# A change to a kernel

A Trainium2 kernel in raw Bass. Each change is traced through the code before it is run; then its result is given, and at the end why.

## The inputs

From the reference program:

~~~python
D_MODEL = 2048
BATCH = 1
SEQ = 512
DEPTH = 2
DEC_BATCH = 8
DEC_SEQ = 4
PAST_LEN = 1024
PAGE_SIZE = 128
N_A_LAYERS = DEPTH // 2
N_B_LAYERS = DEPTH - N_A_LAYERS
D_RNN = (D_MODEL * 5) // 4
LRU_BLOCK = 256
N_LRU_BLOCKS = D_RNN // LRU_BLOCK
CONV_W = 4
LRU_C = 8.0
HEAD_DIM = 128
N_HEADS = D_MODEL // HEAD_DIM
KV_HEADS = 4
GROUP = N_HEADS // KV_HEADS
ATT_WIDTH = N_HEADS * HEAD_DIM
KV_WIDTH = KV_HEADS * HEAD_DIM
Q_BLOCK = 128
LOGIT_BIAS_INIT = -8.0
EPS = 1e-6
kernel_name = "yoco_rglru_stickbreaking_step"
~~~

The reference program's inputs, by name, type and shape:

~~~text
x_prompt: float32 [1, 512, 2048]
x_sample: float32 [8, 4, 2048]
cache_k: float32 [80, 128, 4, 128]
cache_v: float32 [80, 128, 4, 128]
state_conv: float32 [8, 1, 3, 2560]
state_h: float32 [8, 1, 2560]
page_table: int32 [8, 8]
g_pre: float32 [2, 2048]
g_post: float32 [2, 2048]
a_w_in: float32 [1, 2048, 5120]
a_conv_w: float32 [1, 4, 2560]
a_conv_b: float32 [1, 2560]
a_w_r: float32 [1, 10, 256, 256]
a_b_r: float32 [1, 2560]
a_w_i: float32 [1, 10, 256, 256]
a_b_i: float32 [1, 2560]
a_lambda: float32 [1, 2560]
a_w_out: float32 [1, 2560, 2048]
kv_norm: float32 [2048]
w_k: float32 [2048, 512]
w_v: float32 [2048, 512]
b_w_in: float32 [1, 2048, 4096]
b_logit: float32 [1, 16]
b_w_out: float32 [1, 2048, 2048]
~~~

## The kernel

This version passes the check below. Parts that the changes do not touch are left out, as marked.

~~~python
from contextlib import ExitStack
import concourse.bass as bass
from concourse import mybir
F32 = mybir.dt.float32
F32R = mybir.dt.float32r
I32 = mybir.dt.int32
ALU = mybir.AluOpType
ACT = mybir.ActivationFunctionType
P = 128
D = 2048
KD = D // P
SEQ = 512
NB, NT = 8, 4
NS = NB * NT
TOK = SEQ + NS
HALF = TOK // 2
RNN = 2560
KR = RNN // P
BLK = 256
NBLK = RNN // BLK
CW = 4
SW = CW - 1
LRU_C = 8.0
DH = 128
NH, NKV, GRP = 16, 4, 4
KVW = NKV * DH
PAGE = 128
NPAGE = 8
EPS = 1e-6
SCALE = DH ** -0.5
UT = 8
ROW_CW, ROW_CB, ROW_BR, ROW_BI, ROW_LAM, ROW_SC, ROW_SH = 0, 4, 5, 6, 7, 8, 8 + NB * SW
CROWS = ROW_SH + NB
ST_CP, ST_HP, ST_CS, ST_HS = 0, SW, SW + 1, SW + 1 + NB * SW
SCOLS = ST_HS + NB
# ... lines 36 to 51 left out
        self.eng, self.sem, self.origin, self.local = eng, sem, 0, 0
    def done(self, ins):
        ins.then_inc(self.sem, 1)
        self.local += 1
        self.eng.wait_ge(self.sem, self.origin + self.local)
    def loop(self, i, first, per):
        self.start, self.per = self.origin + self.local, per
        self.origin, self.local = (i - first) * per + self.start, 0
    def leave(self, rounds):
        assert self.local == self.per, self.local
        self.origin, self.local = self.start + rounds * self.per, 0
def build(nc, a, out):
    ctx = ExitStack()
    with ctx:
        def sem(name):
            return ctx.enter_context(nc.semaphore(name))
        base = (nc.sbuf_base + 31) // 32 * 32 if isinstance(nc.sbuf_base, int) else 0
        at = [base]
        def sb(name, shape, dt=F32, offset=None):
            size = 4
            for n in shape[1:]:
                size *= n
            if offset is None:
                offset = at[0]
                at[0] += (size + 31) // 32 * 32
            return nc.alloc_sbuf_tensor_at(name, list(shape), dt, offset=offset), offset
        U, U_AT = sb("U", [P, 40, TOK], F32R)
        Y, Y_AT = sb("Y", [P, KR, TOK])
        raw, _ = sb("raw", [P, 2, UT, P])
        WS, _ = sb("WS", [P, 2, 2, UT, P], F32R)
        GW, GW_AT = sb("GW", [P, 2, 2, BLK])
        GWS, GWS_AT = sb("GWS", [P, 2, 2, 2, BLK], F32R)
        T, T_AT = sb("T", [P, 12, 572])
        RS, _ = sb("RS", [P, TOK])
        CH, _ = sb("CH", [P, KR, CROWS])
        C8, _ = sb("C8", [P, 2, KR])
        SM, _ = sb("SM", [P, 8, KR])
        GN, _ = sb("GN", [P, KD, 5])
        SO, _ = sb("SO", [P, KR, SCOLS])
        IDN, _ = sb("IDN", [P, P])
        ONE, _ = sb("ONE", [P, P])
        TRI, _ = sb("TRI", [P, 2, P], F32R)
        MSK, _ = sb("MSK", [P, 2 * P])
        BIAS, _ = sb("BIAS", [P, NH])
        QS, _ = sb("QS", [P, NH * NS])
        KST, _ = sb("KST", [P, NKV, NS])
        VST, _ = sb("VST", [P, KVW])
        PT, _ = sb("PT", [1, NB * NPAGE], I32)
        KVP, _ = sb("KVP", [P, 4, SEQ], F32R, offset=GWS_AT)
        KPG, _ = sb("KPG", [P, 2, NB, KVW], offset=U_AT)
        VPG, _ = sb("VPG", [P, 2, NB, KVW], offset=U_AT + 2 * NB * KVW * 4)
# ... lines 103 to 111 stand in the diff
        xT = nc.dram_tensor("scratch_x", (KD, P, TOK), F32, kind="Internal").ap()
        x1T = nc.dram_tensor("scratch_x1", (KD, P, TOK), F32, kind="Internal").ap()
        masks = sem("masks")
# ... lines 115 to 172 left out
        d_exp = sem("d_exp")
        d_at = sem("d_at")
        d_pv_b = sem("d_pv_b")
# ... lines 176 to 183 stand in the diff
        unit_done = sem("unit_done")
        strip_out = sem("strip_out")
        ident = sem("ident")
        ones = sem("ones")
        rows_t = sem("rows_t")
        rows_c = sem("rows_c")
        lam_abs = sem("lam_abs")
        x_t = sem("x_t")
        x_out = sem("x_out")
        x_high = sem("x_high")
        x_low = sem("x_low")
        x_sq = sem("x_sq")
        sq_sum = sem("sq_sum")
        x_kept = [sem(f"x_kept{n}") for n in range(4)]
        ms_done = sem("ms_done")
        ms_out = sem("ms_out")
        ms_root = sem("ms_root")
        gw_in = sem("gw_in")
        gw_high = sem("gw_high")
        gw_low = sem("gw_low")
# ... lines 204 to 217 left out
        dve_step = sem("dve_step")
# ... lines 219 to 228 left out
        def d_weights(rows):
            return T[0:rows, 4, 0:SEQ].rearrange("p (b k x) -> p k b x", k=NKV, b=NB)
        def d_bank(b):
# ... lines 232 to 239 stand in the diff
        w_i = a["a_w_i"].rearrange("l g (t p) n -> (l g) p t n", p=P)
        def y_slot(kt, part):
# ... lines 242 to 283 stand in the diff
            with sp.Fori(1, NBLK) as i:
                load_block(i, False)
            def load_pair_b(i):
                for s in range(2):
                    t0 = 0
                    for u, tiles in enumerate(B_TILES):
# ... lines 290 to 295 left out
            def reload(src, kept, o):
                if kept:
                    sp.wait_ge(x1_kept, 16 * KD)
                else:
                    sp.wait_ge(x_kept[o % 4], 16 * (o // 4 + 1))
# ... lines 301 to 369 left out
            for n in range(4):
                sp.wait_ge(yt_out, 4 * n + 4)
                sp.wait_ge(yt_out_s, 4 * n + 4)
                cols = slice(n * SEQ, (n + 1) * SEQ)
# ... lines 374 to 379 left out
        def _(pool):
# ... lines 381 to 384 left out
            pool.memset(ONE[:], 1.0).then_inc(ones, 1)
# ... lines 386 to 396 left out
            def fold(of, m, slot, gain):
                pool.wait_ge(unit_in[slot], of * 8 + 16 * (m // 2 + 1))
                g = GN[:, slot * UT:(slot + 1) * UT, gain:gain + 1].to_broadcast([P, UT, P])
                pool.tensor_tensor(raw[:, slot], raw[:, slot], g, ALU.mult).then_inc(w_fold, 1)
            def add_square(n, par, norm_no, first):
                pool.wait_ge(x_sq, n + 1)
                sq = T[:, 4 + par, 0:TOK]
                if first:
                    if norm_no:
                        pool.wait_ge(ms_done, norm_no)
                    ins = pool.tensor_copy(T[:, 6, 0:TOK], sq)
                else:
                    pool.wait_ge(sq_sum, n)
# ... lines 410 to 426 stand in the diff
                                               (T[:, 10, 0:SEQ], VST[0:NS, bass.ds(k * DH, DH)], v_stored, v_p, v_s))[which]
                pool.dma_start(to[0].rearrange("(t p) k d -> p t k d", p=P)[:, :, bass.ds(k, 1), :]
                               .rearrange("p t o d -> p t (o d)"), tile.rearrange("p (t d) -> p t d", t=4)).then_inc(sem_, 16)
                pool.dma_start(to_s.rearrange("b t k d -> (b t) k d")[:, bass.ds(k, 1), :]
# ... lines 431 to 457 left out
            pool.wait_ge(q_low, NH)
            pool.memset(OA[:], 0.0)
            for b in (6, 7):
# ... lines 461 to 470 stand in the diff
                pe.matmul(psum, w_hi, x_hi, start=first, stop=False)
                pe.matmul(psum, w_hi, x_lo, start=False, stop=False)
                return pe.matmul(psum, w_lo, x_hi, start=False, stop=last)
            def unit(m, slot, s, tiles, hi_of, lo_of, first, last, wait_tile=None, halfway=None):
                pe.wait_ge(w_low, m + 1)
                for c, kt in enumerate(tiles):
                    if halfway is not None and c == 2:
                        halfway()
                    if wait_tile is not None:
                        wait_tile(kt)
                    for h in range(2):
                        cols = slice(h * HALF, (h + 1) * HALF)
                        ins = three_pass(PS[:, s % 2, h, 0:HALF], WS[:, slot, 0, c, :], WS[:, slot, 1, c, :],
                                         U[:, hi_of(kt), cols], U[:, lo_of(kt), cols],
                                         first and c == 0, last and c == len(tiles) - 1)
                ins.then_inc(unit_done, 1)
            def x_hi(kt):
                return kt
# ... lines 489 to 529 stand in the diff
                    pe.wait_ge(ms_out, 1)
                for o in range(2):
                    for g in range(2):
# ... lines 533 to 535 left out
                        for k in range(2):
                            for h in range(2):
                                cols = slice(h * HALF, (h + 1) * HALF)
# ... lines 539 to 545 left out
            def pair_b(i, first):
                for s in range(2):
                    pe.wait_ge(strip_out, i * 2 + (SB0 + s - 1))
                    t0 = 0
                    for u, tiles in enumerate(B_TILES):
                        def wait_tile(kt):
                            pe.wait_ge(y_low, kt + 1)
# ... lines 553 to 560 left out
            for n in range(5):
                if n >= 2:
                    pe.wait_ge(st_out, n - 1)
# ... lines 564 to 570 stand in the diff
                a_ = k * 16 + (4 * g + s)
                q0, j = FIRST_Q[s], 3 - s
                if s == 0:
# ... lines 574 to 579 left out
                three_pass(zs[:, s % 2, q0:SEQ], KVP[:, 0, j * P:(j + 1) * P], KVP[:, 1, j * P:(j + 1) * P],
                           U[:, 32 + 2 * (g % 2), q0:SEQ], U[:, 33 + 2 * (g % 2), q0:SEQ], True, True).then_inc(qk_done, 1)
# ... lines 582 to 609 left out
            def turn_kv(k, which):
                pe.wait_ge(strip_out, k * 10 + (SD0 + which + 1))
                if which == 0:
                    if isinstance(k, int) and k == 0:
                        pe.wait_ge(ms_out, 3)
# ... lines 615 to 620 left out
                pe.transpose(zs[0:NS, 1, 0:P], T[:, 6 + which, SEQ:TOK], IDN[:]).then_inc(kv_t, 1)
            def pair(k, off, att=None, tail=None, turn=False, units=True, first=False):
                for s in range(4):
# ... lines 624 to 633 left out
                    if units:
                        if s % 2 == 0:
                            pe.wait_ge(strip_out, k * 10 + (SD0 + off // 2 + s // 2 - 1))
                        def wait_tile(kt):
                            pe.wait_ge(x1_low, kt + 1)
                        unit(k * 20 + (D0 + off + s), s % 2, s // 2, range(s % 2 * UT, (s % 2 + 1) * UT), x_hi, x_lo,
# ... lines 640 to 646 stand in the diff
                        pv(*tail, 3)
                    if turn and s < 2:
                        turn_kv(k, s)
# ... lines 650 to 702 left out
            def d_step(n, slot, pages, before=None, first=False):
# ... lines 704 to 710 left out
                for b in range(NB):
# ... lines 712 to 714 left out
                    for k in range(NKV):
                        cols = slice(k * P + b * 16, k * P + b * 16 + 16)
# ... lines 717 to 721 left out
            pe.wait_ge(strip_out, SE0)
# ... lines 723 to 738 left out
            def pair_e(i, first):
                for s in range(4):
                    if s % 2 == 0:
                        pe.wait_ge(strip_out, i * 2 + (SE0 + s // 2 - 1))
                    def wait_tile(kt):
                        pe.wait_ge(y2_low, kt + 1)
                    unit(i * 4 + (E0 + s), s % 2, s // 2, range(s % 2 * UT, (s % 2 + 1) * UT), x_hi, x_lo,
                         s % 2 == 0, s % 2 == 1, wait_tile if first and s < 2 else None)
# ... lines 747 to 753 stand in the diff
                pe.wait_ge(y_sum, o + 1)
                if o >= 2:
                    pe.wait_ge(yt_out, o - 1)
                    pe.wait_ge(yt_out_s, o - 1)
                for t in range(4):
                    pe.transpose(Z[:, o % 2, 0, t * P:(t + 1) * P], Y[:, o, t * P:(t + 1) * P], IDN[:])
# ... lines 760 to 768 stand in the diff
                    act.wait_ge(unit_in[slot], n * 16 + 16)
                nc.scalar.activation(WS[:, slot, 0, 0:tiles, :], raw[:, slot, 0:tiles, :], ACT.Copy).then_inc(w_high, 1)
# ... lines 771 to 792 stand in the diff
                    act.wait_ge(y_done, i * 2)
                for j in range(2):
                    nc.scalar.activation(T[:, 8 + j, 0:TOK], T[:, 4 + j, 0:TOK], ACT.Tanh,
                                         scale=C8[:, 1, bass.ds(i * 2 + j, 1)]).then_inc(decay, 1)
                for j in range(2):
                    nc.scalar.activation(T[:, 4 + j, 0:TOK], T[:, 4 + j, 0:TOK], ACT.Exp,
                                         scale=C8[:, 0, bass.ds(i * 2 + j, 1)]).then_inc(decay, 1)
            def chain_root(i):
                for j in range(2):
                    act.wait_ge(q_ready, i * 2 + (j + 1))
                    nc.scalar.activation(T[:, 10 + j, 0:TOK], T[:, 10 + j, 0:TOK], ACT.Sqrt).then_inc(q_root, 1)
            def sigmoid_gate(i, j):
                act.wait_ge(strip_out, i * 4 + (3 + j))
                nc.scalar.activation(T[:, j, SW:SW + TOK], Y[:, bass.ds(i * 2 + j, 1), :].rearrange("p o n -> p (o n)"),
# ... lines 807 to 813 stand in the diff
                    if s == 1:
                        act.wait_ge(gw_in, i * 32 + 32)
                        if not first:
                            act.wait_ge(gates_done, i * 4)
                        nc.scalar.activation(GWS[:, 0], GW[:], ACT.Copy).then_inc(gw_high, 1)
                    if s == 2 and not first:
                        chain_root(i - 1)
                    if s in (3, 5):
                        j = (s - 3) // 2
                        act.wait_ge(xc_ready, i * 2 + (j + 1))
                        nc.scalar.activation(U[:, 32 + 2 * j, :], T[:, 2 + j, 0:TOK], ACT.Copy).then_inc(xc_high, 1)
# ... lines 825 to 829 left out
                for o in range(2):
                    for g in range(2):
                        act.wait_ge(gates_done, i * 4 + (2 * o + g + 1))
                        nc.scalar.activation(
                            T[:, 4 + 2 * g + o, 0:TOK].rearrange("p (a n) -> p a n", a=2), Z[:, g, :, 0:HALF],
                            ACT.Sigmoid, bias=CH[:, bass.ds(i * 2 + o, 1), ROW_BR + g].rearrange("p o -> p o")).then_inc(gates_out, 1)
# ... lines 836 to 838 left out
            def y_split(kt):
                act.wait_ge(y_done, kt + 1)
                if kt == 2:
                    act.wait_ge(unit_done, A_UNITS)
                nc.scalar.activation(U[:, y_slot(kt, 0), :], Y[:, kt, :], ACT.Copy).then_inc(y_high, 1)
            chain_decay(NBLK - 1)
            for kt in range(8):
                y_split(kt)
            high(B0 + 1, 1, (B0 + 1) // 2)
            chain_root(NBLK - 1)
            for kt in range(8, KR):
                y_split(kt)
            def square(n, par, src):
                act.wait_ge(sq_sum, n - 1)
                nc.scalar.activation(T[:, 4 + par, 0:TOK], src, ACT.Square).then_inc(x_sq, 1)
            def pair_b(i, first, last):
                for n in range(6):
                    if not (first and n == 0):
                        high(i * 6 + (B0 + n + 1), (n + 1) % 2, i * 3 + (B0 + n + 1) // 2, B_TILES[(n + 1) % 3],
                             folded=last and n == 5)
                    if n == 4:
                        act.wait_ge(strip_out, i * 2 + (SB0 + 1))
                        square(i * 2 + KD, 0, y_one(Y[:, bass.ds(i * 2, 1), :]))
                act.wait_ge(strip_out, i * 2 + (SB0 + 2))
                square(i * 2 + (KD + 1), 1, y_one(Y[:, bass.ds(i * 2 + 1, 1), :]))
            pair_b(0, True, False)
            with act.Fori(1, KD // 2 - 1) as i:
                pair_b(i, False, False)
            pair_b(KD // 2 - 1, False, True)
            root(1)
            high(D0 + 1, 1, (D0 + 1) // 2, folded=True)
            for o in range(KD):
                act.wait_ge(x1_sum, o + 1)
                nc.scalar.activation(U[:, o, :], Y[:, o, :], ACT.Copy).then_inc(x1_high, 1)
                square(2 * KD + o, o % 2, Y[:, o, :])
            high(D0 + 2, 0, 0, folded=True)
            root(2)
            def exp_logits(k, g, s):
                a_ = k * 16 + (4 * g + s)
                q = slice(FIRST_Q[s], SEQ)
                act.wait_ge(z_out, a_ + 1)
                if not (isinstance(a_, int) and a_ == 0):
                    act.wait_ge(sp_ready, a_)
                steps.done(nc.scalar.activation(T[:, 1, q], T[:, 0, q], ACT.Abs))
                steps.done(nc.scalar.activation(T[:, 1, q], T[:, 1, q], ACT.Exp, scale=-1.0))
                nc.scalar.activation(T[:, 1, q], T[:, 1, q], ACT.Ln, bias=1.0).then_inc(l_ready, 1)
            def exp_arg(k, g, s):
# ... lines 886 to 890 left out
                nc.scalar.activation(T[:, 4, q], T[:, 3, q], ACT.Exp).then_inc(at_exp, 1)
            def at_split(k, g, s):
# ... lines 893 to 897 left out
                nc.scalar.activation(U[:, 38, q], T[:, 4, q], ACT.Copy).then_inc(at_high, 1)
# ... lines 899 to 914 left out
            def pair(k, off, g=None, att=None, tail=None, gate=None, turn=False, units=True, first=False, last=False):
                for s in range(4):
# ... lines 917 to 929 left out
                    before = (*att, s - 1) if att and s else (*tail, 3) if tail and s == 0 else None
# ... lines 931 to 977 left out
            def d_exps(n, rows):
# ... lines 979 to 984 left out
                nc.scalar.activation(T[0:rows, 1, q], T[0:rows, 1, q], ACT.Ln, bias=1.0).then_inc(d_l, 1)
# ... lines 986 to 990 left out
                nc.scalar.activation(KVP[:, 0, :], T[:, 2, q], ACT.Copy).then_inc(d_high, 1)
# ... lines 992 to 994 left out
                nc.scalar.activation(d_weights(rows), d_columns(T[0:rows, 3, q]), ACT.Exp).then_inc(d_exp, 1)
            d_exps(0, NS)
            with act.Fori(1, NPAGE + 1) as n:
                steps.loop(n, 1, 2)
                for b in range(0, NB, 2):
# ... lines 1000 to 1002 left out
                    nc.scalar.activation(KPT[:, b % 4, :], d_bank(b), ACT.Copy).then_inc(kp_even, 1)
# ... lines 1004 to 1006 left out
            for o in range(KD):
                nc.scalar.activation(U[:, o, :], Y[:, o, :], ACT.Copy).then_inc(y2_high, 1)
            def pair_e(i, first, last):
                for s in range(4):
                    if not (first and s == 0) and not (last and s == 3):
                        high(i * 4 + (E0 + s + 1), (s + 1) % 2, i * 2 + (E0 + s + 1) // 2)
                    if s == 3:
                        act.wait_ge(strip_out, i * 2 + (SE0 + 1))
                        square(i * 2 + 3 * KD, 0, y_one(Y[:, bass.ds(i * 2, 1), :]))
                act.wait_ge(strip_out, i * 2 + (SE0 + 2))
                square(i * 2 + (3 * KD + 1), 1, y_one(Y[:, bass.ds(i * 2 + 1, 1), :]))
            pair_e(0, True, False)
            with act.Fori(1, KD // 2 - 1) as i:
                pair_e(i, False, False)
            pair_e(KD // 2 - 1, False, True)
            root(3)
            for o in range(KD):
                act.wait_ge(yt_done, o + 1)
                nc.scalar.activation(YO[:, 0:4, o * P:(o + 1) * P], Z[:, o % 2, 0, :].rearrange("p (t n) -> p t n", t=4),
                                     ACT.Copy).then_inc(yt_out, 1)
        @block.vector
        def _(dve):
            steps = Steps(dve, dve_step)
            V = nc.vector
            def low(m, slot, tiles=UT):
# ... lines 1032 to 1066 stand in the diff
            steps.done(V.reciprocal(s2, s_))
            steps.done(V.tensor_tensor(s_, s2, e, ALU.mult))
            steps.done(V.tensor_tensor(s2, s_, s_, ALU.mult))
            steps.done(V.tensor_scalar(q, s2, 1.0 / 19, None, ALU.mult))
            for n in (17, 15, 13, 11, 9, 7, 5, 3):
                steps.done(V.scalar_tensor_tensor(q, q, 1.0 / n, s2, ALU.add, ALU.mult))
# ... lines 1073 to 1077 left out
            def norm(k):
                ms, y, t = T[:, 7, 0:TOK], T[:, 8, 0:TOK], T[:, 9, 0:TOK]
                dve.wait_ge(ms_done, k + 1)
                V.tensor_scalar(halves(ms), Z[:, 0, :, 0:HALF], 1.0 / D, EPS, ALU.mult, ALU.add).then_inc(ms_out, 1)
                dve.wait_ge(ms_root, k + 1)
                steps.done(V.reciprocal(RS[:], y))
                steps.done(V.tensor_tensor(t, RS[:], RS[:], ALU.mult))
# ... lines 1085 to 1095 stand in the diff
                return CH[:, bass.ds(i * 2 + j, 1), row]
# ... lines 1097 to 1103 stand in the diff
                V.tensor_copy(smp[:, :, 0:SW], CH[:, bass.ds(i * 2 + j, 1), ROW_SC:ROW_SH]
                              .rearrange("p o (b w) -> p (o b) w", w=SW))
                ins = V.tensor_tensor(smp[:, :, SW:SW + NT],
                                      ps[:, 1, SEQ - HALF:HALF].rearrange("p (b t) -> p b t", t=NT),
                                      RS[:, SEQ:TOK].rearrange("p (b t) -> p b t", t=NT), ALU.mult)
                ins.then_inc(strip_out, 1)
                dve.wait_ge(strip_out, i * 4 + (j + 1))
# ... lines 1111 to 1123 left out
            def out_gate(i, j):
                dve.wait_ge(unit_done, i * 8 + (4 + 2 * (j + 1)))
                V.tensor_tensor(halves(y_tile(i, j)), PS[:, j % 2, :, 0:HALF], halves(RS[:]), ALU.mult).then_inc(strip_out, 1)
# ... lines 1127 to 1133 left out
            def one_minus_a2(i):
                dve.wait_ge(decay, i * 4 + 4)
                for j in range(2):
# ... lines 1137 to 1139 left out
                    V.scalar_tensor_tensor(q, q, 1.0, T[:, 8 + j, 0:TOK], ALU.add, ALU.mult).then_inc(q_ready, 1)
            def recur(i, j):
# ... lines 1142 to 1149 left out
                steps.done(V.tensor_tensor(b0, b0, SM[:, 5, 0:NB], ALU.add))
                steps.done(V.tensor_tensor_scan(h, av, b, 0.0, ALU.mult, ALU.add))
                st = SO[:, bass.ds(i * 2 + j, 1), :].rearrange("p o c -> p (o c)")
                V.tensor_copy(st[:, ST_HP:ST_HP + 1], h[:, SEQ - 1:SEQ])
                V.tensor_copy(st[:, ST_HS:SCOLS], h[:, SEQ:TOK].rearrange("p (b t) -> p b t", t=NT)[:, :, NT - 1])
# ... lines 1155 to 1161 stand in the diff
                        gated_input(i - 1)
                    if s == 1:
                        dve.wait_ge(gw_high, i + 1)
                        V.tensor_tensor(GWS[:, 1], GW[:], GWS[:, 0].bitcast(F32), ALU.subtract).then_inc(gw_low, 1)
# ... lines 1166 to 1171 left out
                    if s == 5:
                        for j in range(2):
                            dve.wait_ge(xc_high, i * 2 + (j + 1))
                            V.tensor_tensor(U[:, 33 + 2 * j, :], T[:, 2 + j, 0:TOK], U[:, 32 + 2 * j, :].bitcast(F32),
                                            ALU.subtract).then_inc(xc_low, 1)
# ... lines 1177 to 1276 left out
            def pair(k, off, g=None, att=None, tail=None, gate=None, turn=False, units=True, first=False):
                for s in range(4):
                    before = (*att, s - 1) if att and s else (*tail, 3) if tail and s == 0 else None
# ... lines 1280 to 1450 left out
    arrays, ins = {}, {}
# ... lines 1452 to 1454 left out
        ins[name] = nc.dram_tensor(f"in_{name}_dram", x.shape, _mybir.dt.from_np(x.dtype), kind="ExternalInput").ap()
# ... lines 1456 to 1460 left out
~~~

## The check

Each version is built for the chip and then run in the instruction-level simulator with its race detector on. The run must end, and the outputs must be finite and agree with the reference within bounds. A version can fail by a data race, a semaphore race, a deadlock, NaN or inf, wrong values, a read of memory that it has not written, or a refusal by the build. The simulator fills memory that was never written with NaN and refuses most reads of bytes that still belong to an earlier tile.

## Change 1, to the kernel above

~~~diff
--- before.py
+++ after.py
@@ -103,9 +103,12 @@
         KPT, _ = sb("KPT", [P, 4, KVW], offset=U_AT + 4 * NB * KVW * 4)
         OA, _ = sb("OA", [NKV * GRP * NT, 6, KVW], offset=U_AT + (4 * NB + 4) * KVW * 4)
         YO, _ = sb("YO", [P, 5, D], offset=U_AT)
+        WSX, _ = sb("WSX", [P, 2, 2, UT, P], F32R, offset=U_AT + 32 * TOK * 4)
+        SSQ, _ = sb("SSQ", [P, 4, 5])
+        RT, _ = sb("RT", [P, 5, 5])
         xin, _ = sb("xin", [P, 5, D], offset=Y_AT)
         prow, _ = sb("prow", [CROWS, RNN], offset=GW_AT)
-        grow, _ = sb("grow", [5, D], offset=U_AT + 32 * TOK * 4)
+        grow, _ = sb("grow", [5, D], offset=U_AT + 20 * TOK * 4)
         srow, _ = sb("srow", [SCOLS, RNN], offset=GW_AT)
         PS = ctx.enter_context(nc.psum_tensor("PS", [P, 2, 2, 512], F32))
         Z = ctx.enter_context(nc.psum_tensor("Z", [P, 2, 2, 512], F32))
@@ -176,8 +179,13 @@
         d_sum_b = sem("d_sum_b")
         d_turned = sem("d_turned")
         d_out = sem("d_out")
-        x_in = [sem(f"x_in{t}") for t in range(5)]
+        x_in = [sem(f"x_in{c}") for c in range(4)]
+        x_in_s = sem("x_in_s")
+        gains_in = sem("gains_in")
         rows_in = sem("rows_in")
+        ssq_clear = sem("ssq_clear")
+        ssq_done = sem("ssq_done")
+        diag_ready = sem("diag_ready")
         unit_in = [sem("unit_in0"), sem("unit_in1")]
         w_high = sem("w_high")
         w_low = sem("w_low")
@@ -232,8 +240,8 @@
             return PS[:, b % 4 // 2, b % 2, :]
         def halves(ap):
             return ap.rearrange("p (a n) -> p a n", a=2)
-        def strip_psum(s):
-            return PS[:, s % 2, :, 0:HALF]
+        def z_flat(f):
+            return Z[:, f % 2].rearrange("p a n -> p (a n)")[:, 0:TOK]
         w_in_a = a["a_w_in"].rearrange("l (t p) n -> p (l t) n", p=P)
         w_out_a = a["a_w_out"].rearrange("l (t p) n -> p (l t) n", p=P)
         w_r = a["a_w_r"].rearrange("l g (t p) n -> (l g) p t n", p=P)
@@ -242,42 +250,46 @@
             n = 2 * kt + part
             return 36 + n if n < 4 else n - 4
         FIRST_Q = (2 * P, 2 * P, P, 0)
+        FIRST_SPLITS = (0, 2, 8, 9)
         def y_one(ap):
             return ap.rearrange("p o n -> p (o n)")
         @block.sync
         def _(sp):
-            for t in range(4):
-                sp.dma_start(xin[:, t, :], a["x_prompt"][0, t * P:(t + 1) * P, :]).then_inc(x_in[t], 16)
-            sp.dma_start(xin[0:NS, 4, :], a["x_sample"].rearrange("b t d -> (b t) d")).then_inc(x_in[4], 16)
-            sp.dma_start(grow[0:2, :], a["g_pre"]).then_inc(rows_in, 16)
-            sp.dma_start(grow[2:4, :], a["g_post"]).then_inc(rows_in, 16)
-            sp.dma_start(grow[4:5, :], a["kv_norm"].rearrange("(o n) -> o n", o=1)).then_inc(rows_in, 16)
-            sp.dma_start(prow[0:4, :], a["a_conv_w"][0]).then_inc(rows_in, 16)
-            for row, name in ((ROW_CB, "a_conv_b"), (ROW_BR, "a_b_r"), (ROW_BI, "a_b_i"), (ROW_LAM, "a_lambda")):
-                sp.dma_start(prow[row:row + 1, :], a[name]).then_inc(rows_in, 16)
-            sp.dma_start(prow[ROW_SC:ROW_SH, :], a["state_conv"].rearrange("b l w n -> (b l w) n")).then_inc(rows_in, 16)
-            sp.dma_start(prow[ROW_SH:CROWS, :], a["state_h"].rearrange("b l n -> (b l) n")).then_inc(rows_in, 16)
+            sp.dma_start(grow[0:2, :], a["g_pre"]).then_inc(gains_in, 16)
+            sp.dma_start(grow[2:4, :], a["g_post"]).then_inc(gains_in, 16)
+            sp.dma_start(grow[4:5, :], a["kv_norm"].rearrange("(o n) -> o n", o=1)).then_inc(gains_in, 16)
+            def load_x(c):
+                cols = slice(c * 4 * P, (c + 1) * 4 * P)
+                sp.dma_start(xin[:, 0:4, cols], a["x_prompt"][0].rearrange("(t p) d -> p t d", p=P)[:, :, cols])\
+                    .then_inc(x_in[c], 16)
             def load_unit(m, slot, src, tiles=UT, reused=True):
                 if reused:
                     sp.wait_ge(w_low, m - 1)
                 sp.dma_start(raw[:, slot, 0:tiles, :], src).then_inc(unit_in[slot], 16)
+            def load_gates(i, first):
+                if first:
+                    sp.wait_ge(rows_c, 2)
+                else:
+                    sp.wait_ge(gw_low, i)
+                sp.dma_start(GW[:, 0, :, :], w_r[bass.ds(i, 1)].rearrange("o p t n -> p (o t) n")).then_inc(gw_in, 16)
+                sp.dma_start(GW[:, 1, :, :], w_i[bass.ds(i, 1)].rearrange("o p t n -> p (o t) n")).then_inc(gw_in, 16)
             def load_block(i, first):
                 for s, col in enumerate((0, P, RNN, RNN + P)):
-                    for u in range(2):
-                        load_unit(i * 8 + 2 * s + u, u,
-                                  w_in_a[:, u * UT:(u + 1) * UT, bass.ds(i * BLK + col, P)],
-                                  reused=not first or s > 0)
-                    if s == 0:
-                        if first:
-                            sp.wait_ge(rows_c, 4)
-                        else:
-                            sp.wait_ge(gw_low, i)
-                        sp.dma_start(GW[:, 0, :, :], w_r[bass.ds(i, 1)].rearrange("o p t n -> p (o t) n")).then_inc(gw_in, 16)
-                        sp.dma_start(GW[:, 1, :, :], w_i[bass.ds(i, 1)].rearrange("o p t n -> p (o t) n")).then_inc(gw_in, 16)
-                    if s == 0 and first:
-                        for f in range(KD):
-                            sp.wait_ge(x_out, f + 1)
-                            sp.dma_start(xT[f], T[:, f % 4, 0:TOK]).then_inc(x_kept[f % 4], 16)
+                    if not (first and s < 2):
+                        for u in range(2):
+                            load_unit(i * 8 + 2 * s + u, u, w_in_a[:, u * UT:(u + 1) * UT, bass.ds(i * BLK + col, P)])
+                    if s == (2 if first else 0):
+                        load_gates(i, first)
+            def load_first(u):
+                for s in range(2):
+                    load_unit(2 * u + s, s, w_in_a[:, u * UT:(u + 1) * UT, s * P:(s + 1) * P], reused=u > 0)
+            load_x(0)
+            sp.dma_start(xin[0:NS, 4, :], a["x_sample"].rearrange("b t d -> (b t) d")).then_inc(x_in_s, 16)
+            load_first(0)
+            load_x(1)
+            load_first(1)
+            load_x(2)
+            load_x(3)
             sp.dma_start(BIAS[:], a["b_logit"].to_broadcast([P, NH])).then_inc(bias_in, 16)
             sp.dma_start(PT[:], a["page_table"].rearrange("b n -> (b n)").rearrange("(o n) -> o n", o=1)).then_inc(pt_in, 16)
             load_block(0, True)
@@ -410,17 +422,18 @@
                     ins = pool.tensor_tensor(T[:, 6, 0:TOK], T[:, 6, 0:TOK], sq, ALU.add)
                 ins.then_inc(sq_sum, 1)
             for f in range(KD):
-                add_square(f, f % 2, 0, f == 0)
+                pool.wait_ge(x_out, f + 1)
+                pool.dma_start(xT[f], T[:, f % 4, 0:TOK]).then_inc(x_kept[f % 4], 16)
             for n in range(2):
-                add_square(KD + n, n, 1, n == 0)
+                add_square(n, n, 1, n == 0)
             with pool.Fori(1, KD // 2 - 1) as i:
                 for n in range(2):
-                    add_square(i * 2 + (KD + n), n, 1, False)
+                    add_square(i * 2 + n, n, 1, False)
             for n in range(2):
-                add_square(2 * KD - 2 + n, n, 1, False)
+                add_square(KD - 2 + n, n, 1, False)
                 fold(0, D0 + n, n, G_KV)
             for o in range(KD):
-                add_square(2 * KD + o, o % 2, 2, o == 0)
+                add_square(KD + o, o % 2, 2, o == 0)
             k_p, v_p, k_s, v_s = out[4], out[5], out[8], out[9]
             def store_kv(k, which):
                 tile, small, sem_, to, to_s = ((T[:, 9, 0:SEQ], T[0:NS, 11, 0:DH], k_stored, k_p, k_s),
@@ -461,10 +474,10 @@
                 ins = pool.memset(value_sums(b), 0.0)
             ins.then_inc(d_cleared, 1)
             for n in range(2):
-                add_square(3 * KD + n, n, 3, n == 0)
+                add_square(2 * KD + n, n, 3, n == 0)
             with pool.Fori(1, KD // 2) as i:
                 for n in range(2):
-                    add_square(i * 2 + (3 * KD + n), n, 3, False)
+                    add_square(i * 2 + (2 * KD + n), n, 3, False)
         @block.tensor
         def _(pe):
             def three_pass(psum, w_hi, w_lo, x_hi, x_lo, first, last):
@@ -489,41 +502,60 @@
             def x_lo(kt):
                 return KD + kt
             pe.wait_ge(ident, 1)
-            pe.wait_ge(rows_in, 16 * 10)
+            pe.wait_ge(gains_in, 16 * 3)
+            for t in range(KD):
+                ins = pe.transpose(PS[:, 1, 0, t * 5:(t + 1) * 5], grow[:, t * P:(t + 1) * P], IDN[0:5, 0:5])
+            ins.then_inc(rows_t, 1)
+            pe.wait_ge(rows_in, 16 * 7)
             for t in range(KR):
                 ins = pe.transpose(PS[:, 0, t // 10, (t % 10) * CROWS:(t % 10 + 1) * CROWS],
                                    prow[:, t * P:(t + 1) * P], IDN[0:CROWS, 0:CROWS])
             ins.then_inc(rows_t, 1)
-            for t in range(KD):
-                ins = pe.transpose(PS[:, 1, 0, t * 5:(t + 1) * 5], grow[:, t * P:(t + 1) * P], IDN[0:5, 0:5])
-            ins.then_inc(rows_t, 1)
-            for f in range(KD):
+            def turn_x(f):
                 if f >= 2:
                     pe.wait_ge(x_out, f - 1)
+                if f % 4 == 0:
+                    pe.wait_ge(x_in[f // 4], 16)
                 for t in range(4):
-                    if f == 0:
-                        pe.wait_ge(x_in[t], 16)
                     pe.transpose(Z[:, f % 2, 0, t * P:(t + 1) * P], xin[:, t, f * P:(f + 1) * P], IDN[:])
                 if f == 0:
-                    pe.wait_ge(x_in[4], 16)
+                    pe.wait_ge(x_in_s, 16)
                 pe.transpose(Z[:, f % 2, 1, 0:NS], xin[0:NS, 4, f * P:(f + 1) * P], IDN[0:NS, 0:NS]).then_inc(x_t, 1)
+            def first_tile(kt):
+                pe.wait_ge(x_low, kt + 1)
+                if kt == 0:
+                    pe.wait_ge(w_low, 2)
+                    pe.wait_ge(rows_c, 3)
+                if kt == UT:
+                    pe.wait_ge(w_low, 4)
+                w = WS if kt < UT else WSX
+                for s in range(2):
+                    for h in range(2):
+                        cols = slice(h * HALF, (h + 1) * HALF)
+                        ins = three_pass(PS[:, s, h, 0:HALF], w[:, s, 0, kt % UT, :], w[:, s, 1, kt % UT, :],
+                                         U[:, kt, cols], U[:, KD + kt, cols], kt == 0, kt == KD - 1)
+                    if kt % UT == UT - 1:
+                        ins.then_inc(unit_done, 1)
+            for f in range(KD):
+                turn_x(f)
+                if f >= 2:
+                    first_tile(f - 2)
+            first_tile(KD - 2)
+            pe.wait_ge(ones, 1)
+            pe.wait_ge(diag_ready, 1)
+            for t in range(4):
+                pe.matmul(Z[:, 0, 0, t * P:(t + 1) * P], ONE[:], T[:, 6, t * P:(t + 1) * P], start=True, stop=True)
+            pe.matmul(Z[:, 0, 1, 0:NS], ONE[0:NS, :], T[0:NS, 7, 0:NS], start=True, stop=True).then_inc(ms_done, 1)
+            first_tile(KD - 1)
             def norm_sums(k, acc):
                 for h in range(2):
                     ins = pe.matmul(Z[:, 0, h, 0:HALF], ONE[:], acc[:, h * HALF:(h + 1) * HALF], start=True, stop=True)
                 ins.then_inc(ms_done, 1)
             def block_a(i, first):
-                for s in range(4):
-                    if not (first and s < 2):
-                        pe.wait_ge(strip_out, i * 4 + (s - 1))
+                for s in range(2 if first else 0, 4):
+                    pe.wait_ge(strip_out, i * 4 + (s - 1))
                     for u in range(2):
-                        def wait_tile(kt):
-                            pe.wait_ge(x_low, kt + 1)
-                        unit(i * 8 + (2 * s + u), u, s, range(u * UT, (u + 1) * UT), x_hi, x_lo,
-                             u == 0, u == 1, wait_tile if first and s == 0 else None)
-                    if first and s == 0:
-                        pe.wait_ge(ones, 1)
-                        pe.wait_ge(sq_sum, KD)
-                        norm_sums(0, T[:, 6, 0:TOK])
+                        unit(i * 8 + (2 * s + u), u, s, range(u * UT, (u + 1) * UT), x_hi, x_lo, u == 0, u == 1)
                 pe.wait_ge(gw_low, i + 1)
                 pe.wait_ge(xc_low, i * 2 + 2)
                 if first:
@@ -564,7 +596,7 @@
                 for t in range(4):
                     ins = pe.transpose(Z[0:SCOLS, 1, n % 2, t * P:(t + 1) * P], SO[:, 4 * n + t, :], IDN[:])
                 ins.then_inc(st_t, 1)
-            pe.wait_ge(sq_sum, 2 * KD)
+            pe.wait_ge(sq_sum, KD)
             norm_sums(1, T[:, 6, 0:TOK])
             zs, later_sum, o_sum = Z[:, 0], Z[:, 1, 0], Z[:, 1, 1]
             def qk(k, g, s):
@@ -640,7 +672,7 @@
                              s % 2 == 0, s % 2 == 1, wait_tile if first and s < 2 else None,
                              between if att else None)
                         if first and s == 1:
-                            pe.wait_ge(sq_sum, 3 * KD)
+                            pe.wait_ge(sq_sum, 2 * KD)
                             pe.wait_ge(ms_out, 2)
                             norm_sums(2, T[:, 6, 0:TOK])
                     if s == 0 and tail:
@@ -747,7 +779,7 @@
             pair_e(0, True)
             with pe.Fori(1, KD // 2) as i:
                 pair_e(i, False)
-            pe.wait_ge(sq_sum, 4 * KD)
+            pe.wait_ge(sq_sum, 3 * KD)
             norm_sums(3, T[:, 6, 0:TOK])
             pe.wait_ge(ms_out, 4)
             for o in range(KD):
@@ -760,9 +792,8 @@
                 pe.transpose(Z[0:NS, o % 2, 1, 0:P], Y[:, o, SEQ:TOK], IDN[:]).then_inc(yt_done, 1)
         @block.scalar
         def _(act):
-            def high(m, slot, n, tiles=UT, before=True, folded=False):
-                if before:
-                    act.wait_ge(unit_done, m - 1)
+            def high(m, slot, n, tiles=UT, done=None, folded=False):
+                act.wait_ge(unit_done, m - 1 if done is None else done)
                 if folded:
                     act.wait_ge(w_fold, m + (1 - D0))
                 else:
@@ -771,22 +802,46 @@
             def root(k):
                 act.wait_ge(ms_out, k + 1)
                 nc.scalar.activation(T[:, 8, 0:TOK], T[:, 7, 0:TOK], ACT.Sqrt).then_inc(ms_root, 1)
+            def root0():
+                act.wait_ge(ms_out, 1)
+                nc.scalar.activation(RT[:, 1, :], RT[:, 0, :], ACT.Sqrt).then_inc(ms_root, 1)
             steps = Steps(act, act_step)
-            act.wait_ge(rows_c, 1)
-            steps.done(nc.scalar.activation(SM[:, 0, :], CH[:, :, ROW_LAM], ACT.Abs))
-            nc.scalar.activation(SM[:, 1, :], SM[:, 0, :], ACT.Exp, scale=-1.0).then_inc(lam_abs, 1)
-            high(0, 0, 0, before=False)
-            high(1, 1, 0, before=False)
-            act.wait_ge(rows_c, 2)
-            for f in range(KD):
+            act.dma_start(prow[0:4, :], a["a_conv_w"][0]).then_inc(rows_in, 16)
+            for row, name in ((ROW_CB, "a_conv_b"), (ROW_BR, "a_b_r"), (ROW_BI, "a_b_i"), (ROW_LAM, "a_lambda")):
+                act.dma_start(prow[row:row + 1, :], a[name]).then_inc(rows_in, 16)
+            act.dma_start(prow[ROW_SC:ROW_SH, :], a["state_conv"].rearrange("b l w n -> (b l w) n")).then_inc(rows_in, 16)
+            act.dma_start(prow[ROW_SH:CROWS, :], a["state_h"].rearrange("b l n -> (b l) n")).then_inc(rows_in, 16)
+            def square_x(c, t):
+                rows = NS if t == 4 else P
+                n = 5 * c + t
+                if n >= 2:
+                    act.wait_ge(ssq_done, n - 1)
+                nc.scalar.activation(T[0:rows, 4 + n % 2, 0:4 * P], xin[0:rows, t, c * 4 * P:(c + 1) * 4 * P], ACT.Square,
+                                     accum_out=SSQ[0:rows, c, t:t + 1]).then_inc(ssq_done, 1)
+            def x_split(f):
                 act.wait_ge(x_out, f + 1)
                 nc.scalar.activation(U[:, f, :], T[:, f % 4, 0:TOK], ACT.Copy,
                                      scale=GN[:, f, G_PRE0:G_PRE0 + 1]).then_inc(x_high, 1)
-                if f >= 2:
-                    act.wait_ge(sq_sum, f - 1)
-                nc.scalar.activation(T[:, 4 + f % 2, 0:TOK], T[:, f % 4, 0:TOK], ACT.Square).then_inc(x_sq, 1)
-            high(2, 0, 1)
-            root(0)
+            act.wait_ge(rows_c, 1)
+            act.wait_ge(ssq_clear, 1)
+            for c in range(4):
+                for n in range(4):
+                    x_split(4 * c + n)
+                    square_x(c, n)
+                    if 4 * c + n in FIRST_SPLITS:
+                        m = FIRST_SPLITS.index(4 * c + n)
+                        act.wait_ge(unit_in[m % 2], 16 * (m // 2 + 1))
+                        ws = (WS, WSX)[m // 2]
+                        nc.scalar.activation(ws[:, m % 2, 0], raw[:, m % 2], ACT.Copy).then_inc(w_high, 1)
+                if c == 0:
+                    act.wait_ge(x_in_s, 16)
+                square_x(c, 4)
+            root0()
+            high(4, 0, 2, done=2)
+            high(5, 1, 2, done=2)
+            act.wait_ge(rows_c, 3)
+            steps.done(nc.scalar.activation(SM[:, 0, :], CH[:, :, ROW_LAM], ACT.Abs))
+            nc.scalar.activation(SM[:, 1, :], SM[:, 0, :], ACT.Exp, scale=-1.0).then_inc(lam_abs, 1)
             def chain_decay(i):
                 act.wait_ge(gates_out, i * 4 + 4)
                 if not (isinstance(i, int) and i == 0):
@@ -807,7 +862,9 @@
                                      ACT.Sigmoid).then_inc(sg_ready, 1)
             def block_a(i, first):
                 for s in range(8):
-                    if not (first and s < 2):
+                    if first and s == 4:
+                        high(6, 0, 3)
+                    elif not (first and s < 6):
                         high(i * 8 + (s + 1), (s + 1) % 2, i * 4 + (s + 1) // 2)
                     if s == 0 and not first:
                         chain_decay(i - 1)
@@ -1032,35 +1089,54 @@
                 dve.wait_ge(w_high, m + 1)
                 V.tensor_tensor(WS[:, slot, 1, 0:tiles, :], raw[:, slot, 0:tiles, :],
                                 WS[:, slot, 0, 0:tiles, :].bitcast(F32), ALU.subtract).then_inc(w_low, 1)
+            V.memset(SSQ[:], 0.0).then_inc(ssq_clear, 1)
             dve.wait_ge(rows_t, 1)
+            V.tensor_copy(GN[:], PS[:, 1, 0, 0:5 * KD].rearrange("p (t c) -> p t c", c=5)).then_inc(rows_c, 1)
+            dve.wait_ge(rows_t, 2)
             for n in range(2):
                 V.tensor_copy(CH[:, 10 * n:10 * n + 10, :], PS[:, 0, n, 0:10 * CROWS]
-                              .rearrange("p (t c) -> p t c", c=CROWS)).then_inc(rows_c if n else dve_step, 1)
-                if not n:
-                    steps.local += 1
-            dve.wait_ge(rows_t, 2)
-            V.tensor_copy(GN[:], PS[:, 1, 0, 0:5 * KD].rearrange("p (t c) -> p t c", c=5)).then_inc(rows_c, 1)
-            V.memset(T[:, 0:1, 0:1], 0.0).then_inc(rows_c, 1)
-            V.memset(T[:, 1:2, 0:1], 0.0).then_inc(rows_c, 1)
-            low(0, 0)
-            low(1, 1)
-            dve.wait_ge(rows_c, 4)
+                              .rearrange("p (t c) -> p t c", c=CROWS)).then_inc(rows_c, 1)
+            dve.wait_ge(rows_c, 1)
+            def x_copy(f):
+                dve.wait_ge(x_t, f + 1)
+                if f >= 4:
+                    dve.wait_ge(x_kept[f % 4], 16 * (f // 4))
+                V.tensor_copy(T[:, f % 4, 0:TOK], z_flat(f)).then_inc(x_out, 1)
             def x_rest(f):
                 dve.wait_ge(x_high, f + 1)
-                dve.wait_ge(x_out, f + 1)
                 V.scalar_tensor_tensor(U[:, KD + f, :], T[:, f % 4, 0:TOK], GN[:, f, G_PRE0:G_PRE0 + 1],
                                        U[:, f, :].bitcast(F32), ALU.mult, ALU.subtract).then_inc(x_low, 1)
             for f in range(KD):
-                xt = T[:, f % 4, 0:TOK]
-                dve.wait_ge(x_t, f + 1)
-                if f >= 4:
-                    dve.wait_ge(x_kept[f % 4], 16 * (f // 4))
-                    dve.wait_ge(x_sq, f - 3)
-                steps.done(V.tensor_copy(xt[:, 0:SEQ], Z[:, f % 2, 0, :]))
-                V.tensor_copy(xt[:, SEQ:TOK], Z[:, f % 2, 1, 0:NS]).then_inc(x_out, 1)
+                x_copy(f)
                 if f:
                     x_rest(f - 1)
+                if f in FIRST_SPLITS:
+                    m = FIRST_SPLITS.index(f)
+                    dve.wait_ge(w_high, m + 1)
+                    ws = (WS, WSX)[m // 2]
+                    V.tensor_tensor(ws[:, m % 2, 1], raw[:, m % 2], ws[:, m % 2, 0].bitcast(F32), ALU.subtract).then_inc(w_low, 1)
             x_rest(KD - 1)
+            ms, y, r, t = (RT[:, n, :] for n in range(4))
+            dve.wait_ge(ssq_done, 20)
+            steps.done(V.tensor_tensor(SSQ[:, 0:2, :], SSQ[:, 0:2, :], SSQ[:, 2:4, :], ALU.add))
+            steps.done(V.tensor_tensor(ms, SSQ[:, 0, :], SSQ[:, 1, :], ALU.add))
+            V.tensor_scalar(ms, ms, 1.0 / D, EPS, ALU.mult, ALU.add).then_inc(ms_out, 1)
+            dve.wait_ge(ms_root, 1)
+            steps.done(V.reciprocal(r, y))
+            steps.done(V.tensor_tensor(t, r, r, ALU.mult))
+            steps.done(V.tensor_tensor(t, t, ms, ALU.mult))
+            steps.done(V.tensor_scalar(t, t, -0.5, 1.5, ALU.mult, ALU.add))
+            steps.done(V.tensor_tensor(r, r, t, ALU.mult))
+            for n in range(4):
+                V.tensor_scalar(T[:, 6, n * P:(n + 1) * P], IDN[:], r[:, n:n + 1], None, ALU.mult)
+            V.tensor_scalar(T[0:NS, 7, 0:NS], IDN[0:NS, 0:NS], r[0:NS, 4:5], None, ALU.mult).then_inc(diag_ready, 1)
+            dve.wait_ge(ms_done, 1)
+            steps.done(V.tensor_copy(RS[:], z_flat(0)))
+            for n in range(4):
+                dve.wait_ge(x_kept[n], 16 * (KD // 4))
+            steps.done(V.memset(T[:, 0:2, 0:SW], 0.0))
+            low(4, 0)
+            low(5, 1)
             dve.wait_ge(lam_abs, 1)
             e, s_, s2, q = (SM[:, n, :] for n in (1, 2, 3, 4))
             steps.done(V.tensor_scalar(s_, e, 2.0, None, ALU.add))
@@ -1085,11 +1161,6 @@
                 steps.done(V.tensor_tensor(t, t, ms, ALU.mult))
                 steps.done(V.tensor_scalar(t, t, -0.5, 1.5, ALU.mult, ALU.add))
                 steps.done(V.tensor_tensor(RS[:], RS[:], t, ALU.mult))
-            low(2, 0)
-            norm(0)
-            for n in range(4):
-                dve.wait_ge(x_kept[n], 16 * (KD // 4))
-            steps.done(V.memset(T[:, 0:2, 0:SW], 0.0))
             def y_tile(i, j):
                 return Y[:, bass.ds(i * 2 + j, 1), :].rearrange("p o n -> p (o n)")
             def param(i, j, row):
@@ -1097,7 +1168,7 @@
             def branch(i, j):
                 xp, xc = T[:, j, :], T[:, 2 + j, 0:TOK]
                 ps = PS[:, j % 2]
-                dve.wait_ge(unit_done, i * 8 + 2 * (j + 1))
+                dve.wait_ge(unit_done, 3 + j if isinstance(i, int) and i == 0 else i * 8 + 2 * (j + 1))
                 V.tensor_tensor(xp[:, SW:SW + HALF], ps[:, 0, 0:HALF], RS[:, 0:HALF], ALU.mult)
                 V.tensor_tensor(xp[:, SW + HALF:XPS], ps[:, 1, 0:SEQ - HALF], RS[:, HALF:SEQ], ALU.mult)
                 smp = xp[:, XPS:XPW].rearrange("p (b w) -> p b w", w=SW + NT)
@@ -1155,7 +1226,9 @@
                 V.tensor_tensor(y_tile(i, j), y_tile(i, j), h, ALU.mult).then_inc(y_done, 1)
             def block_a(i, first):
                 for s in range(8):
-                    if not (first and s < 2):
+                    if first and s == 4:
+                        low(6, 0)
+                    elif not (first and s < 6):
                         low(i * 8 + (s + 1), (s + 1) % 2)
                     if s == 0 and not first:
                         silu(i - 1, 1)
~~~

### Trace

1. Hunks in order.
 - Allocation: `WSX` over U tiles 32-39, new `SSQ` and `RT`, `grow` moved to U tile 20.
 - Semaphores: `x_in` becomes four, with `x_in_s`, `gains_in`, `ssq_clear`, `ssq_done`, `diag_ready` new.
 - Helpers: `z_flat` replaces `strip_psum`; `FIRST_SPLITS` is added.
 - Sync: x loads by column chunk, first four weight units interleaved, `load_gates` waits `rows_c` 2.
 - Pool: stores xT itself; `add_square` indices all drop by KD.
 - PE: gains transposed first, `turn_x` interleaved with `first_tile`, norm 0 by diagonal matmuls, `sq_sum` waits drop by KD.
 - Act: `high` gains `done`; row DMAs, `square_x`, `x_split`, `root0` are new; the x-phase Square into `x_sq` is removed; block_a skips s<6 except 4.
 - DVE: new start, first splits, norm 0 arithmetic; `branch` waits 3+j for i=0; block_a skips likewise.

2. Space. In bytes: U 87040, Y 43520, raw 8192, WS 16384, GW 4096, GWS 8192, T 27456, RS 2176, CH 3200, C8 160, SM 640, GN 320, SO 2880, IDN 512, ONE 512, TRI 1024, MSK 1024, BIAS 64, QS 2048, KST 512, VST 2048, PT 256. The sum is 212256. SSQ adds 96 and RT 128, giving 212480. 208 KiB is 212992, so 512 bytes remain before any nonzero base. The base is not printed; nothing shows an overflow.

3. Overlay of `grow`. 8192 bytes from tile 20 cover tiles 20-23, the low parts of f=4..7. Only PE reads it. `x_rest(4)` on DVE comes after `dve.wait_ge(rows_t, 1)`, which the last gains transpose raises. Closed.

4. Overlay of `WSX`. 16384 bytes from offset 69632 end at 86016, inside 87040. Could Act's `U[:, 32]` write hit live weights? Its `xc_ready` 1 follows `branch(0, 0)`, which waits `unit_done` 3, raised by the s=0 matmuls of tile 15. Tiles 32 and 33 are bytes 0-4351 of WSX, inside slot 0 (0-8191). Slot 1 is still being read, but tiles 34 and 35 (to byte 8703) wait for j=1 and so `unit_done` 4. No live byte is overwritten.

5. PSUM banks at the start. `first_tile(0)` writes all four PS banks. It waits `rows_c` 3: GN copy, then two CH copies, so the row banks have been read. `turn_x(f)` waits `x_out` f-1 before reusing Z half f%2. The diagonal matmuls into `Z[:, 0]` wait `diag_ready`, which DVE raises after `x_copy(15)`. Their result is r by token in every partition, and the copy of `z_flat(0)` waits `ms_done` 1.

6. First-phase waits by hand. DVE reaches f=2, copies x, and awaits `w_high` 2. Act gives that after `x_split(2)`, `square_x(0, 2)` and `unit_in[1]` 16. `w_low` 2 then releases sync's unit 3 load and `load_x(2)`, `load_x(3)`. `first_tile(8)` needs `w_low` 4; DVE gives it at f=9, needing only x_out 9 and 10, and `turn_x(10)` precedes it. At T reuse, `x_kept` comes from Pool, which needs only `x_out`; Act's reader of the slot is covered by `x_high` f-3, awaited in `x_rest(f-4)`. This phase runs through.

7. Unit counts. Tile 7 raises `unit_done` to 1 and 2, tile 15 to 3 and 4. `high(4, 0, 2, done=2)` reuses WS only after both slots are finished. `high(6, 0, 3)` waits 5, raised by unit 4. Raw loads of units 4 and 5 wait `w_low` 3 and 4. Consistent with the old numbering from unit 4 on.

8. Squares: `SSQ` is cleared behind `ssq_clear`, and its sample column's unused rows stay zero, so ms there is EPS and finite. `square_x` scratch reuse waits `ssq_done` n-1. The xin read is ordered behind `x_out` of the same chunk, and `x_in_s` for t=4. Is the Act Square with accumulation complete before DVE adds? `dve.wait_ge(ssq_done, 20)` counts 4 chunks by 5.

9. The removed block: Act's old loop raised `x_sq` KD times and Pool's raised `sq_sum` KD times. Are the later indices all shifted? Pool now runs `add_square(n, n, 1, n == 0)` from 0, waiting `pool.wait_ge(x_sq, n + 1)`, so 1. PE waits `sq_sum` KD, 2*KD, 3*KD. On Act, no hunk lies between old lines 813 and 1032 (both sides keep the offset 57 there), so these lines stand unchanged: `square(i * 2 + KD, 0, ...)`, `square(2 * KD + o, ...)` and `square(i * 2 + 3 * KD, 0, ...)`.

10. First trip by hand. `pair_b(0, True, False)` at n=4 calls `square(16, ...)`. The definition begins `act.wait_ge(sq_sum, n - 1)`, hence `sq_sum` ≥ 15. At that moment `sq_sum` is 0: its printed increment is in `add_square`, and the x-phase calls are gone. Pool's first `add_square(0)` waits `x_sq` ≥ 1. `x_sq` is raised by the activation inside `square`, which stands after the blocked wait; the other raiser was removed. Act waits for Pool and Pool for Act.

11. Could an unseen line raise either semaphore? In the passing version `add_square` used every index 0 to 4*KD-1, and PE's old waits at KD, 2*KD, 3*KD and 4*KD match exactly those increments. An additional increment would spoil that count, so none is implied. The old sequence worked since 16 earlier increments let n=16 see 15.

12. Weighing. The early phase shows no race, uninitialised read or illegal operand in the printed lines. The cycle between `sq_sum` ≥ 15 and `x_sq` ≥ 1 is met on every schedule once block B's first pair reaches its square; Act then stops, the weight splits stop, and PE and DVE starve. The forecast is a deadlock.

Verdict before the run: it deadlocks (chance of passing: 3 in 100).

### Result

The version deadlocked.

~~~text
DeadlockException: Deadlock detected!
simulate(): machine quiescent with 43 timeline(s) still parked — deadlock:
  core 0 I-11436: parked on SemWait { wait: SyncWait { sync_type: semaphore, id: 183, ant_name: Some("w_low"), wait_mode: sem_ge_reg, wait_value: None, wait_reg: Some("SP_tmp_217") }, receive_overhead_ns: 0 }
  core 0 I-1722: parked on SemWait { wait: SyncWait { sync_type: semaphore, id: 195, ant_name: Some("x_sq"), wait_mode: sem_ge_imm, wait_value: Some(1), wait_reg: None }, receive_overhead_ns: 8 }
  core 0 I-3361: parked on SemWait { wait: SyncWait { sync_type: semaphore, id: 183, ant_name: Some("w_low"), wait_mode: sem_ge_reg, wait_value: None, wait_reg: Some("PE_tmp_3358") }, receive_overhead_ns: 29 }
~~~

## Trying a fix

Steps 9 and 10 found this: Pool's parked wait for `x_sq` 1 is `add_square(0)`, while `square(16, ...)` awaits `sq_sum` 15. All five calls of `square` must drop by KD, and its wait must be skipped for 0 and 1, where the count would be -1 or 0.

~~~diff
--- before.py
+++ after.py
@@ -907,5 +907,6 @@
                 y_split(kt)
             def square(n, par, src):
-                act.wait_ge(sq_sum, n - 1)
+                if not (isinstance(n, int) and n < 2):
+                    act.wait_ge(sq_sum, n - 1)
                 nc.scalar.activation(T[:, 4 + par, 0:TOK], src, ACT.Square).then_inc(x_sq, 1)
             def pair_b(i, first, last):
@@ -916,7 +917,7 @@
                     if n == 4:
                         act.wait_ge(strip_out, i * 2 + (SB0 + 1))
-                        square(i * 2 + KD, 0, y_one(Y[:, bass.ds(i * 2, 1), :]))
+                        square(i * 2, 0, y_one(Y[:, bass.ds(i * 2, 1), :]))
                 act.wait_ge(strip_out, i * 2 + (SB0 + 2))
-                square(i * 2 + (KD + 1), 1, y_one(Y[:, bass.ds(i * 2 + 1, 1), :]))
+                square(i * 2 + 1, 1, y_one(Y[:, bass.ds(i * 2 + 1, 1), :]))
             pair_b(0, True, False)
             with act.Fori(1, KD // 2 - 1) as i:
@@ -928,5 +929,5 @@
                 act.wait_ge(x1_sum, o + 1)
                 nc.scalar.activation(U[:, o, :], Y[:, o, :], ACT.Copy).then_inc(x1_high, 1)
-                square(2 * KD + o, o % 2, Y[:, o, :])
+                square(KD + o, o % 2, Y[:, o, :])
             high(D0 + 2, 0, 0, folded=True)
             root(2)
@@ -1070,7 +1071,7 @@
                     if s == 3:
                         act.wait_ge(strip_out, i * 2 + (SE0 + 1))
-                        square(i * 2 + 3 * KD, 0, y_one(Y[:, bass.ds(i * 2, 1), :]))
+                        square(i * 2 + 2 * KD, 0, y_one(Y[:, bass.ds(i * 2, 1), :]))
                 act.wait_ge(strip_out, i * 2 + (SE0 + 2))
-                square(i * 2 + (3 * KD + 1), 1, y_one(Y[:, bass.ds(i * 2 + 1, 1), :]))
+                square(i * 2 + (2 * KD + 1), 1, y_one(Y[:, bass.ds(i * 2 + 1, 1), :]))
             pair_e(0, True, False)
             with act.Fori(1, KD // 2 - 1) as i:
~~~

Act now numbers its squares 0 to 3*KD-1, as Pool and PE do. Squares 0 and 1 need no `sq_sum` wait: the two scratch tiles hold no earlier square that Pool must read, and `strip_out` still orders them after block A. No space changes. The remaining risk is a race in the new first phase or in a left-out line, which the deadlock may have hidden; the printed orderings look closed, so passing is likely. Chance of passing: 82 in 100.

The patched version passed the check.

The run confirms that lowering the five calls and guarding the wait ends the deadlock in the simulator; the patched version was not run on a chip. The patch cures the fault and gives up no part of the change. The cause's "must be skipped for 0 and 1" is too strong for 1: `sq_sum` ≥ 0 always holds. No run tested the guard or the later calls alone.

## Why change 1 failed

A `wait_ge` for 1 or more is met only by increments that do not themselves depend on it. Before the change, the sixteen x-phase squares and additions had already run when block B began, so its first waits found their counts. The change removed those increments and left Act's numbering as it was.

A chip would hang too: the Trainium skill's hang page lists unsatisfiable semaphore waits as a cause. Not run on a chip.

The trace in hindsight. The forecast was right, and step 10 decided it. Step 9's line-offset argument that the `square` callers stood unchanged is confirmed by the patch, whose search lines applied to them.

Step 6 is false in "needing only x_out 9 and 10": the copies behind `w_high` 3 and 4 also wait `unit_in[0]` and `unit_in[1]` at 32, and `square_x` waits `ssq_done`. Its "Pool, which needs only `x_out`" also passes over left-out Pool lines.

The pass of the patched version, which keeps the early phase unchanged, settles for the simulator the doubts on space, `WSX`, `grow` and PSUM in steps 2 to 5.

To carry over. When a change removes the first increments of a counting semaphore pair and renumbers its users, list every wait on both semaphores, including those in functions the diff does not touch, and evaluate the first trip of each.
